# Rebalancing the adaLN modulation columns between the conv-output and first MLP phases, and reordering the layer-norm mean broadcast on TensorE and ScalarE

A Trainium2 kernel in raw Bass, reviewed for correctness before it was run.

## The reference

~~~python
import jax, jax.numpy as jnp
from jax import lax
import numpy as np
D_MODEL = 2048
BATCH = 1
SEQ = 512
DEPTH = 1
N_MIXERS = 4
D_FF = 4 * D_MODEL
EPS = 1e-6
NEG = -1e30
FORCE = 1e30
CONV_WIDTH = 31
NSA_HEADS = 16
NSA_HEAD_DIM = D_MODEL // NSA_HEADS
NSA_KV_GROUPS = 4
NSA_HPG = NSA_HEADS // NSA_KV_GROUPS
CMP_BLOCK = 32
CMP_STRIDE = 16
SEL_BLOCK = 64
SEL_TOPK = 16
WINDOW = 512
NSA_Q_CHUNK = 32
POOL_WINDOWS = (2, 4, 8, 16)
POOL_GROUPS = len(POOL_WINDOWS)
POOL_GROUP_DIM = D_MODEL // POOL_GROUPS
MLA_HEADS = 16
MLA_NOPE_DIM = 128
MLA_ROPE_DIM = 64
MLA_V_DIM = 128
MLA_Q_RANK = 512
MLA_KV_RANK = 256
ROPE_THETA = 10000.0
MLA_Q_CHUNK = 128
N_USES = tuple((DEPTH - m + N_MIXERS - 1) // N_MIXERS for m in range(N_MIXERS))
kernel_name = "hybrid_conv_nsa_pool_mla_trunk"
def rms_norm(x, g):
    xf = x.astype(jnp.float32)
    y = xf * lax.rsqrt(jnp.mean(xf * xf, axis=-1, keepdims=True) + EPS)
    return (y * g.astype(jnp.float32)).astype(x.dtype)
def layer_norm(x, g, b):
    xf = x.astype(jnp.float32)
    mu = jnp.mean(xf, axis=-1, keepdims=True)
    var = jnp.mean(jnp.square(xf - mu), axis=-1, keepdims=True)
    y = (xf - mu) * lax.rsqrt(var + EPS) * g.astype(jnp.float32) + b.astype(jnp.float32)
    return y.astype(x.dtype)
def masked_softmax(s, mask):
    s = jnp.where(mask, s.astype(jnp.float32), NEG)
    m = jnp.max(s, axis=-1, keepdims=True)
    e = jnp.where(mask, jnp.exp(s - m), 0.0)
    return e / jnp.maximum(jnp.sum(e, axis=-1, keepdims=True), 1e-30)
def apply_rope(x, cos, sin):
    x1, x2 = jnp.split(x.astype(jnp.float32), 2, axis=-1)
    return jnp.concatenate([x1 * cos - x2 * sin, x1 * sin + x2 * cos], axis=-1).astype(x.dtype)
def sq_relu_mlp(h, w1, w2):
    return jnp.square(jax.nn.relu(h @ w1)) @ w2
def conformer_conv(h, w_in, b_in, w_dw, b_dw, ln_g, ln_b, w_out, b_out):
    u = h @ w_in + b_in
    a, gt = jnp.split(u, 2, axis=-1)
    u = a * jax.nn.sigmoid(gt)
    u = lax.conv_general_dilated(
        u, w_dw[:, None, :].astype(u.dtype), window_strides=(1,),
        padding=[(CONV_WIDTH - 1, 0)],
        dimension_numbers=('NWC', 'WIO', 'NWC'),
        feature_group_count=D_MODEL) + b_dw
    u = jax.nn.silu(layer_norm(u, ln_g, ln_b))
    return u @ w_out + b_out
def pool_mixer(h, w, b, scale):
    B_, S_, _ = h.shape
    hg = h.astype(jnp.float32).reshape(B_, S_, POOL_GROUPS, POOL_GROUP_DIM)
    c0 = jnp.pad(jnp.cumsum(hg, axis=1), ((0, 0), (1, 0), (0, 0), (0, 0)))
    t = jnp.arange(S_)
    outs = []
    for gi, win in enumerate(POOL_WINDOWS):
        cg = c0[:, :, gi]
        lo = jnp.maximum(t + 1 - win, 0)
        wsum = cg[:, 1:] - cg[:, lo]
        cnt = jnp.minimum(t + 1, win).astype(jnp.float32)
        outs.append(wsum / cnt[None, :, None] - hg[:, :, gi])
    d = jnp.stack(outs, axis=2).astype(h.dtype)
    y = jnp.einsum('bsgc,gcd->bsgd', d, w).reshape(B_, S_, D_MODEL) + b
    return y * scale
def nsa(h, w_q, w_kv_cmp, w_kv_slc, w_kv_win, cmp_pe, cmp_w1, cmp_w2, w_gate, b_gate, w_o):
    B_, S_, _ = h.shape
    G, HG, DH, QC = NSA_KV_GROUPS, NSA_HPG, NSA_HEAD_DIM, NSA_Q_CHUNK
    q = (h @ w_q).reshape(B_, S_, G, HG, DH)
    def kv(w):
        u = (h @ w).reshape(B_, S_, 2, G, DH)
        return u[:, :, 0], u[:, :, 1]
    kc, vc = kv(w_kv_cmp)
    ks, vs = kv(w_kv_slc)
    kw, vw = kv(w_kv_win)
    gates = jax.nn.sigmoid(h @ w_gate + b_gate).reshape(B_, S_, G, HG, 3)
    n_sub = S_ // CMP_STRIDE
    n_cmp = n_sub - 1
    def compress(x, pe, w1, w2):
        sub = x.reshape(B_, n_sub, CMP_STRIDE, G, DH)
        blk = jnp.concatenate([sub[:, :-1], sub[:, 1:]], axis=2)
        hid = jax.nn.silu(jnp.einsum('bjpgc,pcd->bjgd', blk + pe[:, None, :], w1))
        return hid @ w2
    k_cmp = compress(kc, cmp_pe[0], cmp_w1[0], cmp_w2[0])
    v_cmp = compress(vc, cmp_pe[1], cmp_w1[1], cmp_w2[1])
    cmp_end = jnp.arange(n_cmp) * CMP_STRIDE + CMP_BLOCK - 1
    n_sel = S_ // SEL_BLOCK
    ks_blk = jnp.moveaxis(ks.reshape(B_, n_sel, SEL_BLOCK, G, DH), 3, 1)
    vs_blk = jnp.moveaxis(vs.reshape(B_, n_sel, SEL_BLOCK, G, DH), 3, 1)
    n_topk = min(SEL_TOPK, n_sel)
    sub_per_sel = SEL_BLOCK // CMP_STRIDE
    blk_id = jnp.arange(n_sel)
    bi = jnp.arange(B_)[:, None, None, None]
    gi = jnp.arange(G)[None, :, None, None]
    kw_pad = jnp.pad(kw, ((0, 0), (WINDOW, 0), (0, 0), (0, 0)))
    vw_pad = jnp.pad(vw, ((0, 0), (WINDOW, 0), (0, 0), (0, 0)))
    scale = DH ** -0.5
    def chunk(s0):
        t = s0 + jnp.arange(QC)
        qb = lax.dynamic_slice_in_dim(q, s0, QC, axis=1)
        sc = jnp.einsum('bqghd,bjgd->bghqj', qb, k_cmp) * scale
        p_cmp = masked_softmax(sc, cmp_end[None, :] <= t[:, None])
        o_cmp = jnp.einsum('bghqj,bjgd->bqghd', p_cmp.astype(v_cmp.dtype), v_cmp)
        pg = jnp.pad(jnp.sum(p_cmp, axis=2), ((0, 0), (0, 0), (0, 0), (0, 1)))
        sub_score = pg + jnp.pad(pg[..., :-1], ((0, 0), (0, 0), (0, 0), (1, 0)))
        imp = sub_score.reshape(B_, G, QC, n_sel, sub_per_sel).sum(-1)
        cur = t // SEL_BLOCK
        forced = ((blk_id[None, :] == 0) | (blk_id[None, :] == cur[:, None])
                  | (blk_id[None, :] == cur[:, None] - 1))
        future = blk_id[None, :] > cur[:, None]
        imp = jnp.where(forced, FORCE, jnp.where(future, NEG, imp))
        _, idx = lax.top_k(imp, n_topk)
        ksel = ks_blk[bi, gi, idx]
        vsel = vs_blk[bi, gi, idx]
        kpos = idx[..., None] * SEL_BLOCK + jnp.arange(SEL_BLOCK)
        ss = jnp.einsum('bqghd,bgqnld->bghqnl', qb, ksel) * scale
        smask = (kpos <= t[:, None, None]).reshape(B_, G, 1, QC, -1)
        ps = masked_softmax(ss.reshape(B_, G, HG, QC, -1), smask)
        o_sel = jnp.einsum('bghqm,bgqmd->bqghd', ps.astype(vsel.dtype),
                           vsel.reshape(B_, G, QC, -1, DH))
        kwin = lax.dynamic_slice_in_dim(kw_pad, s0, QC + WINDOW, axis=1)
        vwin = lax.dynamic_slice_in_dim(vw_pad, s0, QC + WINDOW, axis=1)
        wpos = s0 - WINDOW + jnp.arange(QC + WINDOW)
        sw = jnp.einsum('bqghd,bkgd->bghqk', qb, kwin) * scale
        wmask = ((wpos[None, :] <= t[:, None]) & (wpos[None, :] > t[:, None] - WINDOW)
                 & (wpos[None, :] >= 0))
        pw = masked_softmax(sw, wmask)
        o_win = jnp.einsum('bghqk,bkgd->bqghd', pw.astype(vwin.dtype), vwin)
        gb = lax.dynamic_slice_in_dim(gates, s0, QC, axis=1)
        o = gb[..., 0:1] * o_cmp + gb[..., 1:2] * o_sel + gb[..., 2:3] * o_win
        return o.reshape(B_, QC, G * HG * DH)
    o = lax.map(chunk, jnp.arange(S_ // QC) * QC)
    o = jnp.moveaxis(o, 0, 1).reshape(B_, S_, NSA_HEADS * DH)
    return o @ w_o
def mla(h, w_dq, q_norm_g, w_uq, w_dkv, kv_norm_g, w_uk, w_uv, w_o):
    B_, S_, _ = h.shape
    H, QC = MLA_HEADS, MLA_Q_CHUNK
    pos = jnp.arange(S_, dtype=jnp.float32)
    inv_freq = ROPE_THETA ** (-jnp.arange(0, MLA_ROPE_DIM, 2, dtype=jnp.float32) / MLA_ROPE_DIM)
    ang = pos[:, None] * inv_freq[None, :]
    cos, sin = jnp.cos(ang), jnp.sin(ang)
    cq = rms_norm(h @ w_dq, q_norm_g)
    qf = (cq @ w_uq).reshape(B_, S_, H, MLA_NOPE_DIM + MLA_ROPE_DIM)
    q_nope = qf[..., :MLA_NOPE_DIM]
    q_rope = apply_rope(qf[..., MLA_NOPE_DIM:], cos[:, None, :], sin[:, None, :])
    kv = h @ w_dkv
    ckv = rms_norm(kv[..., :MLA_KV_RANK], kv_norm_g)
    k_rope = apply_rope(kv[..., MLA_KV_RANK:], cos, sin)
    k_nope = (ckv @ w_uk).reshape(B_, S_, H, MLA_NOPE_DIM)
    v = (ckv @ w_uv).reshape(B_, S_, H, MLA_V_DIM)
    scale = (MLA_NOPE_DIM + MLA_ROPE_DIM) ** -0.5
    kpos = jnp.arange(S_)
    def block(s0):
        qn = lax.dynamic_slice_in_dim(q_nope, s0, QC, axis=1)
        qr = lax.dynamic_slice_in_dim(q_rope, s0, QC, axis=1)
        s = (jnp.einsum('bqhd,bkhd->bhqk', qn, k_nope)
             + jnp.einsum('bqhr,bkr->bhqk', qr, k_rope)) * scale
        mask = kpos[None, :] <= (s0 + jnp.arange(QC))[:, None]
        p = masked_softmax(s, mask).astype(v.dtype)
        return jnp.einsum('bhqk,bkhd->bqhd', p, v)
    o = lax.map(block, jnp.arange(S_ // QC) * QC)
    o = jnp.moveaxis(o, 0, 1).reshape(B_, S_, H * MLA_V_DIM)
    return o @ w_o
def setup_inputs(seed: int = 0) -> dict:
    key = jax.random.key(seed)
    it = iter(jax.random.split(key, 48))
    f32 = jnp.float32
    NA, NB, NC, ND = N_USES
    D, H, DH, G = D_MODEL, NSA_HEADS, NSA_HEAD_DIM, NSA_KV_GROUPS
    def w(shape, fan_in, gain=1.0):
        return jax.random.normal(next(it), shape, f32) * (gain * fan_in ** -0.5)
    def small(shape, s=0.02):
        return jax.random.normal(next(it), shape, f32) * s
    def gain(shape):
        return 1.0 + jax.random.normal(next(it), shape, f32) * 0.05
    return {
        "x": jax.random.normal(next(it), (BATCH, SEQ, D), f32),
        "c": jax.random.normal(next(it), (BATCH, D), f32),
        "ada_w": w((DEPTH, D, 6 * D), D, 0.5),
        "ada_b": small((DEPTH, 6 * D)),
        "norm1_g": gain((DEPTH, D)),
        "norm2_g": gain((DEPTH, D)),
        "mlp_w1": w((DEPTH, D, D_FF), D),
        "mlp_w2": w((DEPTH, D_FF, D), D_FF),
        "final_g": gain((D,)),
        "conv_w_in": w((NA, D, 2 * D), D),
        "conv_b_in": small((NA, 2 * D)),
        "conv_w_dw": w((NA, CONV_WIDTH, D), CONV_WIDTH),
        "conv_b_dw": small((NA, D)),
        "conv_ln_g": gain((NA, D)),
        "conv_ln_b": small((NA, D)),
        "conv_w_out": w((NA, D, D), D),
        "conv_b_out": small((NA, D)),
        "nsa_w_q": w((NB, D, H * DH), D),
        "nsa_w_kv_cmp": w((NB, D, 2 * G * DH), D),
        "nsa_w_kv_slc": w((NB, D, 2 * G * DH), D),
        "nsa_w_kv_win": w((NB, D, 2 * G * DH), D),
        "nsa_cmp_pe": small((NB, 2, CMP_BLOCK, DH), 0.1),
        "nsa_cmp_w1": w((NB, 2, CMP_BLOCK, DH, DH), CMP_BLOCK * DH),
        "nsa_cmp_w2": w((NB, 2, DH, DH), DH),
        "nsa_w_gate": w((NB, D, 3 * H), D),
        "nsa_b_gate": small((NB, 3 * H)),
        "nsa_w_o": w((NB, H * DH, D), H * DH),
        "pool_w": w((NC, POOL_GROUPS, POOL_GROUP_DIM, POOL_GROUP_DIM), POOL_GROUP_DIM),
        "pool_b": small((NC, D)),
        "pool_scale": 1.0 + small((NC, D), 0.1),
        "mla_w_dq": w((ND, D, MLA_Q_RANK), D),
        "mla_q_norm_g": gain((ND, MLA_Q_RANK)),
        "mla_w_uq": w((ND, MLA_Q_RANK, MLA_HEADS * (MLA_NOPE_DIM + MLA_ROPE_DIM)), MLA_Q_RANK),
        "mla_w_dkv": w((ND, D, MLA_KV_RANK + MLA_ROPE_DIM), D),
        "mla_kv_norm_g": gain((ND, MLA_KV_RANK)),
        "mla_w_uk": w((ND, MLA_KV_RANK, MLA_HEADS * MLA_NOPE_DIM), MLA_KV_RANK),
        "mla_w_uv": w((ND, MLA_KV_RANK, MLA_HEADS * MLA_V_DIM), MLA_KV_RANK),
        "mla_w_o": w((ND, MLA_HEADS * MLA_V_DIM, D), MLA_HEADS * MLA_V_DIM),
    }
def reference(x, c, ada_w, ada_b, norm1_g, norm2_g, mlp_w1, mlp_w2, final_g,
              conv_w_in, conv_b_in, conv_w_dw, conv_b_dw, conv_ln_g, conv_ln_b, conv_w_out, conv_b_out,
              nsa_w_q, nsa_w_kv_cmp, nsa_w_kv_slc, nsa_w_kv_win, nsa_cmp_pe, nsa_cmp_w1, nsa_cmp_w2,
              nsa_w_gate, nsa_b_gate, nsa_w_o,
              pool_w, pool_b, pool_scale,
              mla_w_dq, mla_q_norm_g, mla_w_uq, mla_w_dkv, mla_kv_norm_g, mla_w_uk, mla_w_uv, mla_w_o):
    cs = jax.nn.silu(c)
    for i in range(DEPTH):
        kind, u = i % N_MIXERS, i // N_MIXERS
        mod = cs @ ada_w[i] + ada_b[i]
        sh1, sc1, g1, sh2, sc2, g2 = [m[:, None, :] for m in jnp.split(mod, 6, axis=-1)]
        h = rms_norm(x, norm1_g[i]) * (1 + sc1) + sh1
        if kind == 0:
            y = conformer_conv(h, conv_w_in[u], conv_b_in[u], conv_w_dw[u], conv_b_dw[u],
                               conv_ln_g[u], conv_ln_b[u], conv_w_out[u], conv_b_out[u])
        elif kind == 1:
            y = nsa(h, nsa_w_q[u], nsa_w_kv_cmp[u], nsa_w_kv_slc[u], nsa_w_kv_win[u],
                    nsa_cmp_pe[u], nsa_cmp_w1[u], nsa_cmp_w2[u], nsa_w_gate[u], nsa_b_gate[u], nsa_w_o[u])
        elif kind == 2:
            y = pool_mixer(h, pool_w[u], pool_b[u], pool_scale[u])
        else:
            y = mla(h, mla_w_dq[u], mla_q_norm_g[u], mla_w_uq[u], mla_w_dkv[u], mla_kv_norm_g[u],
                    mla_w_uk[u], mla_w_uv[u], mla_w_o[u])
        x = x + g1 * y
        h = rms_norm(x, norm2_g[i]) * (1 + sc2) + sh2
        x = x + g2 * sq_relu_mlp(h, mlp_w1[i], mlp_w2[i])
    return rms_norm(x, final_g)
_drawn_inputs = setup_inputs
def setup_inputs(seed=0):
    import zlib
    import numpy as np
    out = dict(_drawn_inputs(seed))
    spreads = {}
    factors = {'norm1_g': 5.772,
     'conv_b_in': 8.0,
     'conv_b_dw': 8.0,
     'conv_ln_g': 5.117,
     'conv_ln_b': 8.0,
     'conv_b_out': 8.0,
     'norm2_g': 3.304}
    for name, (base, spread) in spreads.items():
        noise = np.random.default_rng([zlib.crc32(name.encode()), seed]).standard_normal(out[name].shape)
        drawn = base * np.exp(spread * noise) if base else spread * noise
        out[name] = __import__('jax').numpy.asarray(drawn.astype(out[name].dtype))
    for name, factor in factors.items():
        out[name] = (out[name] * factor).astype(out[name].dtype)
    return out
~~~

## The kernel before

This version passed the check below.

Parts that the change does not touch are left out, as marked.

~~~python
from contextlib import ExitStack
import numpy as np
import concourse.bass as bass
from concourse import mybir
F32 = mybir.dt.float32
F32R = mybir.dt.float32r
ALU = mybir.AluOpType
ACT = mybir.ActivationFunctionType
ET = mybir.EngineType
P = 128
D = 2048
T = 512
KC = D // P
FF = 4 * D
BLK = 8
NBLK = FF // P // BLK
TAPS = 31
BEGIN = (29, 28)
SIDE = (30, 27, 26, 25, 24, 23)
SIDE_LAST = 5
PE_TAPS = 11
EPS = 1e-6
TILES = 16
U = TILES * P
RAW = 4
WS = 2
ADA0 = 32
ADA0_SLOTS = 4
ADA0_DEEP = 16
ROW = 2 * T
A0, A1, B0, B1, C0, C1 = 0, 8, 32, 40, 48, 56
LO_POOL = B0 + 2
M_G1, M_SC2, M_SH2, M_G2 = 2 * KC, 3 * KC, 4 * KC, 5 * KC
ADA = 6 * KC
ADA_LN = 1
ADA_B0, ADA_B1, ADA_C0 = (0, 0, 1, 1, 3, 3, 3, 3), (1, 2, 3, 3, 3, 3, 3, 2), (3, 2, 2, 2, 2, 2, 0, 0)
ADA_B = 2 * KC
ADA_C = ADA_B + ADA_LN + sum(ADA_B0) + sum(ADA_B1)
G2_LATE = ADA_C + sum(ADA_C0)
SH2_EARLY = ADA_C - M_SH2
QUARTERS = D // T
PAIRS = 7
GATES = (2, 2, 2, 2, 2, 3, 3)
SUB = 4
NSUB = FF // P // SUB
HALF = U // 2
RING = 4
PROD = 7
FORM = SUB // 2 * (T // 2)
SLOTS_U = 2 * 2
LAST_PAIR = 2 * NSUB - 3
LAST_SLOTS = 2 * PROD + (LAST_PAIR - 1) * (SLOTS_U + PROD)
LATE = 14
HALVES = 24
SIDE_AT = {0: 1, 2: 2, 3: 3, 5: 4, 6: 5, 8: 6, 9: 7, 11: 8, 12: 9, 14: 10, 15: 11, 17: 12, 19: 13, 21: 14}
SQUARE_AT = {1: 0, 4: 1, 5: 2, 7: 3, 8: 4, 10: 5, 11: 6, 13: 7, 14: 8, 16: 9, 17: 10, 19: 11, 20: 12, 22: 13}
GLU_AT = {1: (4, 6), 2: (5, 14), 3: (6, 22), 5: (7, 3), 6: (8, 10), 7: (9, 16), 8: (10, 22), 10: (11, 8),
          11: (12, 15), 12: (13, 20)}
FIN_POOL = 11
PLAIN = (4, 6)
SMALL_G1 = 2 * KC + 5 + 2
PARAMS = [("ada_b", ADA), ("norm1_g", KC), ("norm2_g", KC), ("final_g", KC), ("b_in", 2 * KC), ("b_dw", KC),
          ("ln_g", KC), ("ln_b", KC), ("b_out", KC), ("w_dw", KC * TAPS)]
COL, _n = {}, 0
for _name, _w in PARAMS:
    COL[_name] = _n
    _n += _w
NPAR = _n
def trunk_kernel(nc, xT, c, w, ada, par, out):
    x_d = xT.rearrange("(k p) t -> p k t", p=P)
    out_d = out.rearrange("(k p) t -> p k t", p=P)
    with ExitStack() as ctx:
        def sb(name, shape, dt=F32, scope=ctx):
            wide = int(np.prod(shape[1:])) % T == 0
            return scope.enter_context(nc.sbuf_tensor(name, shape, dt, align_bytes=ROW if wide else 32))
        def sem(name):
            return ctx.enter_context(nc.semaphore(name))
        pr = sb("pr", [P, NPAR])
        mod = sb("mod", [P, ADA])
        modb = sb("modb", [P, ADA])
        b1p = sb("b1p", [P, 2 * KC])
        g1b = sb("g1b", [P, KC])
        st = sb("st", [P, 16])
        ones = sb("ones", [P, 1])
        ident = sb("ident", [P, P])
        dump = sb("dump", [P, 1])
        eps = sb("eps", [P, 1])
        with ExitStack() as first:
            sb("hhi_low", [P, KC * T // 2], scope=first)
            ada_h = sb("ada_h", [P, 2, U], scope=first)
        with ExitStack() as last:
            fhi = sb("fhi", [P, SUB * T], F32R, scope=last)
            flo = sb("flo", [P, SUB * T], F32R, scope=last)
        hhi = sb("hhi", [P, KC * T], F32R)
        xb = sb("xb", [P, KC * T])
        with ExitStack() as first:
            sb("hlo_low", [P, KC * T // 2], scope=first)
            ada_l = sb("ada_l", [P, 2, U], scope=first)
        with ExitStack() as last:
            xf = sb("xf", [P, KC * T], scope=last)
        hlo = sb("hlo", [P, KC * T], F32R)
        raw = sb("raw", [P, RAW, U])
        whi = sb("whi", [P, WS, U], F32R)
        wlo = sb("wlo", [P, WS, U], F32R)
        rstd = sb("rstd", [P, T])
        quad = sb("quad", [P, 4 * T])
# ... lines 107 to 119 left out
        ps = ctx.enter_context(nc.psum_tensor("ps", [P, 8, T], F32))
        mu = ssum
        diags = adar[:, 1, 0:PE_TAPS * P]
        side_sum = (pacc[:], tb)
# ... lines 124 to 169 left out
        root_done = sem("root_done")
        spread_done = sem("spread_done")
        rstd_done = sem("rstd_done")
        warm = sem("warm")
        dv = sem("dv")
# ... lines 175 to 252 left out
        def shifts_until(k):
            return next(j + 1 for j in range(8) if k < SH2_EARLY + sum(ADA_C0[:j + 1]))
        def adds_until(c):
            return (len(SIDE) - 1) * c
        SIDE_ADDS = adds_until(KC - 1) + SIDE_LAST - 1
# ... lines 258 to 281 left out
        def total(p, n, lo=0, size=2 * T):
            return xb[:, bass.ds(p * KC * T // 2 + n * 2 * T + lo, size)]
        def sum_of(s, n):
            return sums[(0, 1, 0 if s else 2, 1 if s else 0)[n]].rearrange("p (j t) -> p j t", j=2)
        def parked(v):
            return xb[:, KC * T // 2 + v * T:KC * T // 2 + (v + 1) * T]
        OPERAND = (0, 3, 0, 3, 1, 2, 1)
        TERMS = (None, None, 1, 3, None, 2, 4)
        FORM_ORDER = ((0, 1, 2, 3, 4, 5, 6), (0, 2, 3, 1, 4, 5, 6))
        @block.sync
        def _(sp):
# ... lines 293 to 307 left out
            def load_x(i):
                sp.dma_start(xb[:, 4 * i * T:4 * (i + 1) * T].rearrange("p (k t) -> p k t", t=T),
                             x_d[:, 4 * i:4 * i + 4, :]).then_inc(x_in[i], 16)
            sp.dma_start(csb[0:1, :], c.rearrange("(a n) -> a n", a=1)).then_inc(c_in, 16)
# ... lines 312 to 346 left out
            def x_again(g):
                sp.wait_ge(hf_ready, KC + 4 * g + 4)
                sp.dma_start(xb[:, 4 * g * T:4 * (g + 1) * T].rearrange("p (k t) -> p k t", t=T),
                             x_d[:, 4 * g:4 * g + 4, :]).then_inc(xr_in[g], 16)
            def load_unit_b(q):
# ... lines 352 to 372 left out
            for j in range(8):
                if j:
                    load_unit_b(B0 + 3 + j)
                if 1 <= j <= 4:
                    x_again(j - 1)
                for _ in range(ADA_B0[j]):
                    load_ada_b(a)
                    a += 1
            load_unit_b(B1 + 3)
            for j in range(8):
                for _ in range(ADA_B1[j]):
                    load_ada_b(a)
                    a += 1
                if j < 7:
                    load_unit_b(B1 + j + 4)
            def park(i):
                sp.wait_ge(x1_done, KC)
                sp.dma_start(out_d[:, 4 * i:4 * i + 4, :], xb[:, 4 * i * T:4 * (i + 1) * T].rearrange(
                    "p (k t) -> p k t", t=T)).then_inc(x1_parked, 16)
            def load_set(g):
# ... lines 393 to 409 left out
            for j in range(8):
                if 1 <= j <= 4:
                    load_unit_b(C0 + 3 + j)
                for _ in range(ADA_C0[j]):
                    if a < G2_LATE:
                        load_ada_b(a)
# ... lines 416 to 469 left out
        def _(pe):
# ... lines 471 to 548 left out
                    high(bank, slot, k, ch(hlo, k), False)
                pe.wait_ge(wlo_done, off + (q + 1))
                for k in range(KC):
                    last = low(bank, slot, k, ch(hhi, k), k == KC - 1)
                last.then_inc(unit_done, 1)
            def token_sums(bank, col0, src, start):
                for j in range(T // P):
                    last = pe.matmul(ps[:, bank, col0 + j:col0 + j + 1], src[:, j * P:(j + 1) * P], ones[:],
                                     start=start and j == 0, stop=False, skip_group_check=True)
                return last
            def keep_busy(n, bank, seen=None):
                if seen is not None:
                    pe.wait_ge(whi_done, seen)
                for _ in range(n):
                    pe.matmul(ps[:, bank, :], whi[:, 0, 0:P], whi[:, 0, 0:T], start=True, stop=True,
                              skip_group_check=True)
            def full_sum(bank, src, start):
                return pe.matmul(ps[:, bank, :], ones[:].to_broadcast([P, P]), src, start=start, stop=False,
                                 skip_group_check=True)
            def spread(bank, col0):
                for j in range(T // P):
                    last = pe.matmul(ps[:, bank, j * P:(j + 1) * P], st[:, col0 + j:col0 + j + 1].to_broadcast([P, P]),
                                     ident[:], start=j == 0, stop=False, skip_group_check=True)
                last.then_inc(spread_done, 1)
            pe.wait_ge(ones_set, 1)
            pe.wait_ge(c_in, 16)
            for n in range(D // T):
                pe.matmul(ps[:, n, :], ones[0:1, :].to_broadcast([1, P]), csb[0:1, n * T:(n + 1) * T], start=True,
                          stop=True, skip_group_check=True).then_inc(c_spread, 1)
            for i in range(KC // 2):
                pe.wait_ge(pair_done, i + 1)
                last = pe.matmul(ps[0:1, 6, :], ones[:], x_squares[2 * i % 4][:], start=i == 0, stop=i == KC // 2 - 1,
                                 skip_group_check=True)
                last.then_inc(xsq_used, 1)
            pe.wait_ge(row_copied, 1)
            for j in range(T // P):
                last = pe.matmul(ps[:, 5, j:j + 1], ta[0:1, j * P:(j + 1) * P], ones[0:1, :], start=j == 0,
                                 stop=False, skip_group_check=True)
            last.then_inc(stat_done, 1)
            pe.wait_ge(ident_set, 1)
            pe.wait_ge(root_done, 1)
            spread(7, 8)
            pe.wait_ge(cs_ready, D // T)
            keep_busy(8, 0, 1)
            pe.wait_ge(rstd_done, 1)
            outer_units_first(A0)
            for s in range(2):
                pe.wait_ge(glu_done, s + 1)
                inner_unit(0, 2 * s, A1 + 2 * s)
                inner_unit(1, 2 * s + 1, A1 + 2 * s + 1)
            with loop(ET.PE, 1, 6) as i:
                for s in range(2):
                    pe.wait_ge(glu_done, 2 * i + (3 + s))
                    inner_unit(0, 2 * s, A1 + 2 * s, 4 * i)
                    inner_unit(1, 2 * s + 1, A1 + 2 * s + 1, 4 * i)
            pe.wait_ge(glu_done, KC)
            pe.wait_ge(diag_done, PE_TAPS)
            for j in range(PE_TAPS - 1, -1, -1):
                if j == PE_TAPS - 6:
                    pe.wait_ge(s1_done, KC)
                    token_sums(0, 0, s1, True)
                back = TAPS - 1 - j
                last = pe.matmul(ps[:, 3, back:T], diags[:, j * P:(j + 1) * P], ch(xb, KC - 1, 0, T - back),
                                 start=j == PE_TAPS - 1, stop=False, skip_group_check=True)
            last.then_inc(pe_taps_done, 1)
            pe.wait_ge(s2_done, KC)
            token_sums(1, 0, s2, True)
            full_sum(4, s1[:], True)
            pe.wait_ge(conv_done, KC)
            token_sums(0, 0, ch(xb, KC - 1), False).then_inc(mean_in, 1)
            pe.wait_ge(csq_done, KC)
            token_sums(1, 0, late_squares[1], False).then_inc(ln_used, 1)
            full_sum(4, ch(xb, KC - 1), False).then_inc(spread_done, 1)
            pe.wait_ge(whi_done, B0 + 1)
            keep_busy(1, 6)
            pe.wait_ge(root_done, 2)
            spread(2, 8)
            keep_busy(9, 6)
            pe.wait_ge(rstd_done, 3)
            outer_units(B0, KC)
            for s in range(2):
                pe.wait_ge(x1_done, s + 1)
                inner_unit(s, s, B1 + s)
            with loop(ET.PE, 1, 4) as i:
                for s in range(2):
                    pe.wait_ge(x1_done, 2 * i + (7 + s))
                    inner_unit(s, s, B1 + s, 2 * i)
            pe.wait_ge(ss1_done, KC - 1)
            token_sums(2, 0, ssum, True)
            keep_busy(5, 5, C0)
            pe.wait_ge(x1sq_done, KC)
            token_sums(2, 0, sig, False).then_inc(stat_done, 1)
            keep_busy(2, 5, C0)
            pe.wait_ge(root_done, 3)
            spread(3, 8)
            keep_busy(4, 5, C0 + 1)
            pe.wait_ge(rstd_done, 4)
            outer_units(C0, 2 * KC)
            def hidden_unit(g, v):
                bank = 6 + v
                pe.wait_ge(evac, PROD * (g - 1) + 4)
                for h in range(2):
                    n = unit_at(g, v, h)
                    pe.wait_ge(s_hi, n + 1)
                    for k in range(8):
                        tile = ring(whi, n)[:, k * P:(k + 1) * P]
                        pe.matmul(ps[:, bank, :], tile, ch(hhi, 8 * h + k), start=h == 0 and k == 0, stop=False,
                                  skip_group_check=True)
                        pe.matmul(ps[:, bank, :], tile, ch(hlo, 8 * h + k), start=False, stop=False,
                                  skip_group_check=True)
                    pe.wait_ge(s_lo, n + 1)
                    for k in range(8):
                        last = pe.matmul(ps[:, bank, :], ring(wlo, n)[:, k * P:(k + 1) * P], ch(hhi, 8 * h + k),
                                         start=False, stop=False, skip_group_check=True)
                    last.then_inc(s_mm, 1)
            def product(g, i):
                n, bank = prod_at(g, i), 2 * (i % 4)
                pe.wait_ge(s_hi, n + 1)
                pe.wait_ge(form_lo, PROD * (g // 2) + FORM_ORDER[g > 1].index(i) + 1)
                if g and i < 3:
                    pe.wait_ge(evac, PROD * (g - 1) + 5 + i)
                if g >= 2 and i == 3:
                    pe.wait_ge(relu_done, SUB * (g // 2 - 1) + 2 * (g % 2) + 2)
                if i > 3:
                    pe.wait_ge(evac, PROD * g + i - 3)
                for tt in range(2):
                    for j in range(2):
                        right = ring(whi, n)[:, j * T:(j + 1) * T]
                        pe.matmul(ps[:, bank + tt, :], form(dhi, i, j, tt), right, start=i < 4 and j == 0, stop=False,
                                  skip_group_check=True)
                        pe.matmul(ps[:, bank + tt, :], form(dlo, i, j, tt), right, start=False, stop=False,
                                  skip_group_check=True)
                pe.wait_ge(s_lo, n + 1)
                for tt in range(2):
                    for j in range(2):
                        last = pe.matmul(ps[:, bank + tt, :], form(dhi, i, j, tt), ring(wlo, n)[:, j * T:(j + 1) * T],
                                         start=False, stop=False, skip_group_check=True)
                last.then_inc(s_mm, 1)
            def products(g):
                if g == 0:
                    pe.wait_ge(first_hidden, SUB)
                for i in range(PROD):
                    if g == 0 and 2 <= i < 4:
                        pe.wait_ge(parked_relu, 2 * (i - 1))
                    product(g, i)
# ... lines 694 to 729 left out
            token_sums(0, 0, ssum, True)
            keep_busy(3, 3)
            pe.wait_ge(x2sq_done, KC)
            token_sums(0, 0, ta, False).then_inc(stat_done, 1)
            keep_busy(3, 3)
            pe.wait_ge(root_done, 4)
            spread(1, 8)
            spread(2, 8)
        @block.scalar
        def _(act):
            def split_hi(q, off=0):
                wait_raw(act, q, off)
                if q >= WS:
                    act.wait_ge(unit_done, q - WS + 1 + off)
                act.activation(whi[:, q % WS, :], raw_slot(q), ACT.Copy).then_inc(whi_done, 1)
            def preload(func):
                act.wait_ge(ones_set, 1)
                act.activation(dump[:], ones[:], func).then_inc(warm, 1)
            def root(n, bank):
                act.wait_ge(stat_done, n)
                if n == 1:
                    act.wait_ge(eps_set, 1)
                act.activation(st[:, 4:8], ps[:, bank, 0:4], ACT.Sqrt, scale=1.0 / D, bias=eps[:]).then_inc(var_done, 1)
            def copy_rstd(n, bank):
                act.wait_ge(spread_done, n)
                act.activation(rstd[:], ps[:, bank, :], ACT.Copy).then_inc(rstd_done, 1)
            def h_hi(k, n, src):
                act.wait_ge(hf_ready, n + 1)
                act.activation(ch(hhi, k), src[:], ACT.Copy).then_inc(hhi_done, 1)
            def c_silu(n):
                act.wait_ge(c_spread, n + 1)
                act.activation(csb[:, n * T:(n + 1) * T], ps[:, n, :], ACT.Silu).then_inc(cs_ready, 1)
            def x_square(k):
                act.wait_ge(x_in[k // 4], 16)
                if k >= 4:
                    act.wait_ge(xsq_used, k // 2 - 1)
                act.activation(x_squares[k % 4][:], ch(xb, k), ACT.Square).then_inc(xsq_done, 1)
            c_silu(0)
            for k in range(4):
# ... lines 769 to 774 left out
            act.wait_ge(xsq_used, KC // 2)
            act.activation(ta[0:1, :], ps[0:1, 6, :], ACT.Copy).then_inc(row_copied, 1)
            root(1, 5)
            split_hi(0)
            def scale_shift(k):
                act.wait_ge(ada_used, 2 * k + 1)
                act.activation(modb[:, 2 * k:2 * k + 1], mod[:, 2 * k:2 * k + 1], ACT.Identity,
                               scale=col("norm1_g", k), bias=b1p[:, k:k + 1]).then_inc(small, 1)
                act.wait_ge(ada_used, 2 * k + 2)
                act.activation(modb[:, 2 * k + 1:2 * k + 2], mod[:, 2 * k + 1:2 * k + 2], ACT.Identity,
                               bias=col("ada_b", 2 * k + 1)).then_inc(small, 1)
            def h_first(k):
# ... lines 787 to 790 left out
                if k // 2 in PLAIN[1:]:
                    act.wait_ge(unit_done, PLAIN[0] + 1)
                act.activation(h_of(k)[:], scaled0[k % 2][:], ACT.Identity, scale=modb[:, 2 * k:2 * k + 1],
                               bias=modb[:, 2 * k + 1:2 * k + 2]).then_inc(hf_ready, 1)
                h_hi(k, k, h_of(k))
# ... lines 796 to 808 left out
            def sigmoid(c, bank, n):
                act.wait_ge(glu_done, n)
                act.activation(sig[:], ps[:, bank, :], ACT.Sigmoid, bias=col("b_in", c + KC)).then_inc(sig_done, 1)
            def c_square(c):
                act.wait_ge(conv_done, c + 1)
                if c < LATE:
                    act.wait_ge(s2_done, c + 1)
                out = sq if c < LATE else late_squares[c - LATE]
                act.activation(out[:], ch(xb, c), ACT.Square).then_inc(csq_done, 1)
            def tap(out, c, j, **kw):
                back = TAPS - 1 - j
                return act.activation(out[:, back:T], ch(xb, c, 0, T - back), scale=col("w_dw", c * TAPS + j), **kw)
            def begin_sums(c):
                act.wait_ge(glu_done, c + 1)
                if c < 2:
                    act.wait_ge(acc_clear, 2 * c + 2)
                else:
                    act.wait_ge(conv_done, c - 1)
                for n, j in enumerate(BEGIN):
                    tap(ps[:, 4 + 2 * n + c % 2, :], c, j, func=ACT.Copy).then_inc(acc_set, 1)
            def side_products(c):
                act.wait_ge(glu_done, c + 1)
                if c >= 2:
                    act.wait_ge(conv_done, c - 1)
                if c:
                    act.wait_ge(side_add, adds_until(c))
                tap(side_sum[c % 2], c, SIDE[0], func=ACT.Identity, bias=col("b_dw", c)).then_inc(side_mul, 1)
                for out, j in zip(products, SIDE[1:SIDE_LAST if c == KC - 1 else None]):
                    tap(out, c, j, func=ACT.Copy).then_inc(side_mul, 1)
            def diagonals(j0, j1):
                for j in range(j0, j1):
                    act.activation(diags[:, j * P:(j + 1) * P], ident[:], ACT.Copy,
                                   scale=col("w_dw", (KC - 1) * TAPS + j)).then_inc(diag_done, 1)
            for c in range(3):
                act.wait_ge(bank_done, 2 * c + 2)
                sigmoid(c, 2 * c + 1, c)
            act.wait_ge(unit_done, A1)
            sigmoid(3, 7, 3)
            act.wait_ge(taps_in, 16)
            begin_sums(0)
            split_hi(9)
            act.wait_ge(ada_used, ADA0)
            side_products(0)
            begin_sums(1)
            act.wait_ge(ident_set, 1)
            for i in range(HALVES):
                q, c = A1 + i, 4 + i // 2
                if i % 2 and c < KC - 1:
                    act.wait_ge(unit_done, q + 1)
                    sigmoid(c, 2 * (c % 2) + 1, c)
                if i < HALVES - 1:
                    split_hi(q + 2)
                if i in SIDE_AT:
                    if SIDE_AT[i] >= 2:
                        begin_sums(SIDE_AT[i])
                    side_products(SIDE_AT[i])
                if i in SQUARE_AT:
                    c_square(SQUARE_AT[i])
                if i == HALVES - 2:
                    sigmoid(KC - 1, 2, KC - 1)
                if i == 18:
                    diagonals(0, 6)
                if i == 20:
                    diagonals(6, PE_TAPS)
            c_square(KC - 2)
            begin_sums(KC - 1)
            side_products(KC - 1)
            split_hi(B0 + 1)
            preload(ACT.Sqrt)
            c_square(KC - 1)
            act.wait_ge(ln_var, 1)
            act.activation(st[:, 8:12], st[:, 4:8], ACT.Sqrt).then_inc(root_done, 1)
            act.wait_ge(spread_done, 2)
            act.activation(mu[:], ps[:, 4, :], ACT.Copy, scale=1.0 / D).then_inc(rstd_done, 1)
            preload(ACT.Silu)
            def z_hi(k):
                act.wait_ge(ac, k + 1)
                act.activation(ch(hhi, k), silus[k % 3][:], ACT.Copy).then_inc(hhi_done, 1)
            def z(k):
                if k == 1:
                    z_hi(0)
                if k < KC:
                    act.wait_ge(hf_ready, KC + k + 1)
                    if k >= 3:
                        act.wait_ge(hlo_done, KC + k - 2)
                    act.activation(silus[k % 3][:], normed[k % 2][:], ACT.Silu, scale=col("ln_g", k),
                                   bias=col("ln_b", k)).then_inc(ac, 1)
                if k >= 2:
                    z_hi(k - 1)
            for k in range(7):
                z(k)
            for j in range(7):
                split_hi(B0 + 2 + j)
                for k in range(4 * j + 7, 4 * j + 11):
                    if k <= KC:
                        z(k)
            def bias_x(n):
                act.wait_ge(xr_in[n // 4], 16)
                act.activation(ch(xb, n), ch(xb, n), ACT.Identity, bias=g1b[:, n:n + 1]).then_inc(x1_biased, 1)
            def x1_square(n):
                act.wait_ge(x1_done, n + 1)
                if n >= 2:
                    act.wait_ge(ss1_done, n - 1)
                act.activation(x1_squares[n % 2][:], ch(xb, n), ACT.Square).then_inc(x1sq_done, 1)
            act.wait_ge(small, SMALL_G1 - 2)
            for n in range(8):
                bias_x(n)
            split_hi(B1 + 1)
            for n in range(8):
                x1_square(n)
            act.wait_ge(small, SMALL_G1)
            for n in range(8, KC):
                bias_x(n)
            for j in range(7):
                split_hi(B1 + 2 + j)
                x1_square(8 + j)
            preload(ACT.Sqrt)
            x1_square(KC - 1)
            root(2, 2)
            split_hi(C0 + 1)
            def h2_hi(k):
                if k >= SH2_EARLY:
                    act.wait_ge(small, SMALL_G1 + 3 + shifts_until(k))
                act.wait_ge(hf_ready, 2 * KC + k + 1)
                act.activation(ch(hhi, k), normed2[k % 4][:], ACT.Identity, bias=modb[:, M_SH2 + k:M_SH2 + k + 1]
                               ).then_inc(hhi_done, 1)
            act.wait_ge(small, SMALL_G1 + 3)
            for k in range(4):
                h2_hi(k)
            for j in range(7):
                if j < 6:
                    split_hi(C0 + 2 + j)
                for k in (2 * j + 4, 2 * j + 5):
                    if k < KC:
                        h2_hi(k)
            def unit_hi(g, v, h):
                n = unit_at(g, v, h)
                act.wait_ge(u_in[v], 16 * (g - 1))
                act.wait_ge(s_mm, n - RING + 1)
                act.activation(ring(whi, n), raw[:, 2 + v, h * HALF:(h + 1) * HALF], ACT.Copy).then_inc(s_hi, 1)
            def prod_hi(g, i):
                n = prod_at(g, i)
                act.wait_ge(pset_in[g % 2], 64 * (g // 2 + 1))
                if TERMS[i] is not None:
# ... lines 953 to 955 left out
                else:
                    act.wait_ge(s_mm, n - RING + 1)
                act.activation(product_ring(whi, n), quarter_tiles(g, OPERAND[i]), ACT.Copy).then_inc(s_hi, 1)
            def last_hi(m):
                n, g = LAST_SLOTS + m, LAST_PAIR + 1 + m // 4
# ... lines 961 to 963 left out
                else:
                    act.wait_ge(n_done, 2 * (m - RING) + 2)
                act.activation(ring(whi, n), raw[:, set_slot(g) + m % 4 // 2, m % 2 * HALF:(m % 2 + 1) * HALF], ACT.Copy
                               ).then_inc(s_hi, 1)
            def slot_hi(n):
# ... lines 969 to 978 left out
            def form_part(s, i):
# ... lines 980 to 987 left out
                else:
                    act.wait_ge(form_sum, 4 * s + {1: 3, 2: 1, 3: 2, 5: 4}[i])
                    src = sum_of(s, {1: 2, 2: 0, 3: 1, 5: 3}[i])
                act.activation(form(dhi, i), src, ACT.Copy).then_inc(form_hi, 1)
            def park_relu(v):
                if v < 3:
# ... lines 994 to 1026 left out
            for g in range(2, LAST_PAIR + 1):
# ... lines 1028 to 1044 left out
                if g == LAST_PAIR:
                    for k in range(SUB):
                        act.wait_ge(hid_done, SUB * (NSUB - 2) + k + 1)
                        act.activation(ch(fhi, k), ch(hid, k), ACT.Copy).then_inc(late_hi, 1)
                for i in range(PROD):
                    slot_hi(prod_at(g, i) + RING)
            for m in range(BLK):
# ... lines 1052 to 1054 left out
                for n in (2 * m, 2 * m + 1):
# ... lines 1056 to 1059 left out
                    act.wait_ge(x2sq_done, n + 1)
                    act.activation(ch(xf, n), ch(xf, n), ACT.Copy, scale=col("final_g", n)).then_inc(fg_done, 1)
            root(3, 0)
            copy_rstd(6, 2)
        @block.vector
        def _(dve):
# ... lines 1066 to 1083 left out
            def scale_x(k):
                if k >= 2:
                    dve.wait_ge(hf_ready, k - 1)
                if k == 0:
                    dve.wait_ge(spread_done, 1)
                if k == 1:
                    dve.wait_ge(rstd_done, 1)
                dve.tensor_tensor(scaled0[k % 2][:], ch(xb, k), rstd[:] if k else ps[:, 7, :], ALU.mult
                                  ).then_inc(scaled_done, 1)
            def split_lo(q, off=0):
# ... lines 1094 to 1152 left out
            def glu(c, bank):
                dve.wait_ge(sig_done, c + 1)
                dve.scalar_tensor_tensor(ch(xb, c), ps[:, bank, :], col("b_in", c), sig[:], ALU.add, ALU.mult
                                         ).then_inc(glu_done, 1)
            def conv(c):
# ... lines 1158 to 1161 left out
                for n, j in enumerate(taps):
# ... lines 1163 to 1167 left out
                    out = acc[n % 2][:, back:T]
                    dve.scalar_tensor_tensor(out, ch(xb, c, 0, T - back), col("w_dw", c * TAPS + j), out,
                                             ALU.mult, ALU.add).then_inc(dv, 1)
                    steps[0] += 1
# ... lines 1172 to 1176 left out
                if not shared:
                    dve.tensor_tensor(ch(xb, c), acc[0], part, ALU.add).then_inc(conv_done, 1)
                    return
                back = TAPS - PE_TAPS
                dve.wait_ge(pe_taps_done, 1)
                chain(dve.tensor_tensor(ch(xb, c), acc[0], part, ALU.add))
                dve.tensor_tensor(ch(xb, c, back, T - back), ch(xb, c, back, T - back), ps[:, 3, back:T], ALU.add
                                  ).then_inc(conv_done, 1)
            for c in range(4):
# ... lines 1186 to 1212 left out
            def z(k):
                if k < KC:
                    if k >= 2:
                        dve.wait_ge(hf_ready, KC + k - 1)
                    dve.tensor_tensor(scaled[k % 2][:], ch(xb, k), mu[:], ALU.subtract).then_inc(dv, 1)
                    steps[0] += 1
                lo = k - 3 if k > 3 else 0 if k == 2 else None
                if lo is not None:
                    lo_part(lo, KC + lo, silus[lo % 3])
                if k < KC:
# ... lines 1223 to 1225 left out
                    if k == 0:
                        dve.wait_ge(spread_done, 3)
                    if k == 1:
                        dve.wait_ge(rstd_done, 3)
                    dve.tensor_tensor(normed[k % 2][:], scaled[k % 2][:], rstd[:] if k else ps[:, 2, :], ALU.mult
                                      ).then_inc(hf_ready, 1)
                    if k == 0:
                        dve.tensor_copy(rstd[:], ps[:, 2, :]).then_inc(rstd_done, 1)
            dve.wait_ge(rstd_done, 2)
            def gate1(n0, seen):
                g = slice(M_G1 + n0, M_G1 + n0 + KC // 2)
# ... lines 1237 to 1244 left out
            for j in range(8):
                if j:
                    split_lo(B0 + 1 + j)
                    for k in range(4 * j + 3, min(4 * j + 7, KC + 3)):
                        z(k)
                for _ in range(ADA_B0[j]):
                    ada_reduce(a)
                    a += 1
                    if a == M_G1 + KC // 2:
                        gate1(0, n_small)
            assert n_small + 4 == SMALL_G1
            assert M_G1 + KC // 2 <= a == ADA_B + ADA_LN + sum(ADA_B0)
            def x1(n):
                if n < 7:
# ... lines 1259 to 1261 left out
                dve.wait_ge(x1_biased, n + 1)
                dve.scalar_tensor_tensor(ch(xb, n), ps[:, n if n < 8 else n % 2, :], modb[:, M_G1 + n:M_G1 + n + 1],
                                         ch(xb, n), ALU.mult, ALU.add).then_inc(x1_done, 1)
            for n in range(8):
                x1(n)
# ... lines 1267 to 1269 left out
            for j in range(8):
                if j == 7:
                    add_squares(KC - 2, ss1_done, x1sq_done, x1_squares[KC % 2])
                for _ in range(ADA_B1[j]):
                    ada_reduce(a)
                    a += 1
# ... lines 1276 to 1298 left out
            def h2(k):
                if k >= 4:
                    dve.wait_ge(hlo_done, 2 * KC + k - 3)
                dve.scalar_tensor_tensor(normed2[k % 4][:], ch(xb, k), modb[:, M_SC2 + k:M_SC2 + k + 1],
                                         rstd[:] if k else ps[:, 3, :], ALU.mult, ALU.mult).then_inc(hf_ready, 1)
            def h2_lo(k):
                dve.wait_ge(hhi_done, 2 * KC + k + 1)
                dve.scalar_tensor_tensor(ch(hlo, k), normed2[k % 4][:], modb[:, M_SH2 + k:M_SH2 + k + 1],
                                         f(ch(hhi, k)), ALU.add, ALU.subtract).then_inc(hlo_done, 1)
            dve.wait_ge(spread_done, 4)
            for k in range(4):
                h2(k)
                if k == 0:
                    dve.tensor_copy(rstd[:], ps[:, 3, :]).then_inc(rstd_done, 1)
                    dve.wait_ge(rstd_done, 4)
                else:
                    h2_lo(k - 1)
            split_lo(C0 + 1)
            for j in range(8):
# ... lines 1318 to 1325 left out
                a0 = a
                for _ in range(ADA_C0[j]):
                    ada_reduce(a)
                    a += 1
# ... lines 1330 to 1501 left out
            dve.wait_ge(fg_done, KC)
            dve.wait_ge(spread_done, 5)
            for n in range(FIN_POOL):
                dve.tensor_tensor(ch(xf, n), ch(xf, n), ps[:, 1, :], ALU.mult).then_inc(fin_dve, 1)
        @block.gpsimd
        def _(pool):
# ... lines 1508 to 1511 left out
            def c_sums(c):
                pool.wait_ge(conv_done, c + 1)
                pool.wait_ge(s1_done, c + 1)
                pool.tensor_tensor(s1[:], s1[:], ch(xb, c), ALU.add).then_inc(s1_done, 1)
                pool.wait_ge(csq_done, c + 1)
                pool.wait_ge(s2_done, c + 1)
# ... lines 1518 to 1557 left out
            pool.wait_ge(fg_done, KC)
            pool.wait_ge(rstd_done, 5)
            for n in range(FIN_POOL, KC):
                pool.tensor_tensor(ch(xf, n), ch(xf, n), rstd[:], ALU.mult).then_inc(fin_pool, 1)
# ... lines 1562 to 1585 left out
def kernel(x, c, ada_w, ada_b, norm1_g, norm2_g, mlp_w1, mlp_w2, final_g, conv_w_in, conv_b_in, conv_w_dw,
# ... lines 1587 to 1608 left out
    aps = {n: nc.dram_tensor(n, a.shape, F32, kind="ExternalInput").ap() for n, a in arrays.items()}
    out = nc.dram_tensor("out", (D, T), F32, kind="ExternalOutput").ap()
# ... lines 1611 to 1615 left out
~~~

## The change

The change shortens two transitions of the trunk. One modulation column moves from the end of the B1 phase to the sixth step of the C0 phase, so the second RMS norm can start sooner while the total of reduced columns stays the same. At the layer norm, the all-partition sum of the conv output is issued as soon as the last channel chunk exists. ScalarE therefore copies the mean while VectorE still works on the variance, and two more filler matmuls keep TensorE busy until the root arrives.

~~~diff
--- before.py
+++ after.py
@@ -32,9 +32,9 @@
 LO_POOL = B0 + 2
 M_G1, M_SC2, M_SH2, M_G2 = 2 * KC, 3 * KC, 4 * KC, 5 * KC
 ADA = 6 * KC
 ADA_LN = 1
-ADA_B0, ADA_B1, ADA_C0 = (0, 0, 1, 1, 3, 3, 3, 3), (1, 2, 3, 3, 3, 3, 3, 2), (3, 2, 2, 2, 2, 2, 0, 0)
+ADA_B0, ADA_B1, ADA_C0 = (0, 0, 1, 1, 3, 3, 3, 3), (1, 2, 3, 3, 3, 3, 3, 1), (3, 2, 2, 2, 2, 3, 0, 0)
 ADA_B = 2 * KC
 ADA_C = ADA_B + ADA_LN + sum(ADA_B0) + sum(ADA_B1)
 G2_LATE = ADA_C + sum(ADA_C0)
 SH2_EARLY = ADA_C - M_SH2
@@ -615,13 +615,13 @@
             token_sums(1, 0, s2, True)
             full_sum(4, s1[:], True)
             pe.wait_ge(conv_done, KC)
             token_sums(0, 0, ch(xb, KC - 1), False).then_inc(mean_in, 1)
+            full_sum(4, ch(xb, KC - 1), False).then_inc(spread_done, 1)
             pe.wait_ge(csq_done, KC)
             token_sums(1, 0, late_squares[1], False).then_inc(ln_used, 1)
-            full_sum(4, ch(xb, KC - 1), False).then_inc(spread_done, 1)
             pe.wait_ge(whi_done, B0 + 1)
-            keep_busy(1, 6)
+            keep_busy(3, 6)
             pe.wait_ge(root_done, 2)
             spread(2, 8)
             keep_busy(9, 6)
             pe.wait_ge(rstd_done, 3)
@@ -875,12 +875,12 @@
             side_products(KC - 1)
             split_hi(B0 + 1)
             preload(ACT.Sqrt)
             c_square(KC - 1)
+            act.wait_ge(spread_done, 2)
+            act.activation(mu[:], ps[:, 4, :], ACT.Copy, scale=1.0 / D).then_inc(rstd_done, 1)
             act.wait_ge(ln_var, 1)
             act.activation(st[:, 8:12], st[:, 4:8], ACT.Sqrt).then_inc(root_done, 1)
-            act.wait_ge(spread_done, 2)
-            act.activation(mu[:], ps[:, 4, :], ACT.Copy, scale=1.0 / D).then_inc(rstd_done, 1)
             preload(ACT.Silu)
             def z_hi(k):
                 act.wait_ge(ac, k + 1)
                 act.activation(ch(hhi, k), silus[k % 3][:], ACT.Copy).then_inc(hhi_done, 1)
~~~

## The check

The check is the build for the chip, then a run in the instruction-level simulator with its race detector on. The run must end, and the outputs must be finite and agree with the reference within bounds. The ways it can end:

A. it passes
B. a data race: two accesses to the same memory (SBUF, PSUM or DRAM) that nothing orders, a PSUM bank conflict among them
C. a semaphore race: a wait that different increments can meet, or an increment or clear that is not ordered with a wait and can change what the wait sees
D. deadlock or hang: instructions wait on each other for ever, whether the build finds the cycle, the simulator stops, or the run times out
E. NaN or inf turns up in an output or on the way
F. wrong values: finite, but they differ from the reference by more than the check allows
G. a read of memory that was never written or still holds another tile's data, or an access out of bounds
H. the build refuses the kernel: no space, an operand or instruction that the hardware rules do not allow, or a check of the builder such as low-precision accumulation
I. the chip stops the program with an error

## The review, before the run

**Layer-norm reorder, counts.** `spread_done` still reaches 1 from `spread(7, 8)`, 2 from `full_sum(4, ch(xb, KC - 1), False)` and 3 from `spread(2, 8)`. The moved `full_sum` needs only `conv_done` at KC, which was waited on just above it.

ScalarE issues `c_square(KC - 1)` before its new `act.wait_ge(spread_done, 2)`. TensorE signals 2 before it waits for `csq_done`, so there is no cycle. `rstd_done` still reaches 2 from the mean copy. `root_done` 2 now follows it in the same queue, and nothing in the mean copy depends on that root.

**Layer-norm reorder, PSUM.** The sum in bank 4 is started by `full_sum(4, s1[:], True)` and finished by the moved call. The token sums between them are in bank 0, so no start flag clears another group's bits. The Trainium skill's PSUM page makes a collision a matter of bank and quadrant. ScalarE reads bank 4 while TensorE writes banks 1 and 6, which is safe. `keep_busy(3, 6)` only lengthens existing use of bank 6.

**Layer-norm reorder, SBUF.** `mu` is `ssum`, and it is now written before `ln_var` and possibly before the token sums of `late_squares[1]` finish. This can be a race if `ssum` shares bytes with that square or another live buffer. Those allocations are not shown, so a small risk remains.

**Column totals.** `ADA_B0` sums to 14, `ADA_B1` goes from 20 to 19, and `ADA_C0` from 13 to 14. `ADA_C` = 32+1+14+19 = 66, where it was 67. `G2_LATE` stays at 80 = `M_G2`. All sc2 columns (48 to 63) are still reduced before C0. The loads use the same tuples, so they stay in step.

**Derived constant, the least trusted place.** `SH2_EARLY = ADA_C - M_SH2` falls from 67-64 = 3 to 66-64 = 2. Only shift columns 0 and 1 now exist before the C0 loop.

- ScalarE runs `for k in range(4): h2_hi(k)`. For k = 2 the test `k >= SH2_EARLY` is now true.
- `shifts_until(2)` is 1, because 2 < 2 + 3. The wait becomes `small >= SMALL_G1 + 4`.
- That fourth step stands for the first C0 batch, columns 66 to 68. `mod` column 66 comes from `ada_reduce(a)` under `for _ in range(ADA_C0[j])` at j = 0 in the VectorE block.
- Before that loop VectorE runs its prologue: `h2(k)`, then `h2_lo(k - 1)` for k = 1, 2, 3. The last call is `h2_lo(2)`, which waits `hhi_done >= 2 * KC + 3` = 35.
- `hhi_done` has 16 from the first norm, 16 from the conv activation, and one for each `h2_hi`. Value 35 is `h2_hi(2)` itself.

So VectorE stands in `h2_lo(2)` for ScalarE's `h2_hi(2)`. ScalarE stands there for a shift that needs VectorE's reduction after the prologue. Both queues are in order, and no visible ScalarE code raises `small` here. If GpSimd made the add, it would still need that reduction.

TensorE then stalls in `outer_units(C0, 2 * KC)` for the later `hhi_done` counts. With the old value of 3, the prologue's h2_lo(0), h2_lo(1) and h2_lo(2) used exactly the three early shifts. There was no slack to give away.

**Other failures.** Values, shapes and dtypes are unchanged. A hidden assert on the early count could stop the build first, but none is visible.

A 3%, B 4%, C 1%, D 88%, E 0%, F 1%, G 1%, H 2%, I 0%.
Forecast: D

## The result

The version deadlocked.

~~~text
DeadlockException: Deadlock detected!
simulate(): machine quiescent with 52 timeline(s) still parked — deadlock:
  core 0 I-10189: parked on SemWait { wait: SyncWait { sync_type: semaphore, id: 150, ant_name: Some("small"), wait_mode: sem_ge_imm, wait_value: Some(43), wait_reg: None }, receive_overhead_ns: 4 }
  core 0 I-13388: parked on SemWait { wait: SyncWait { sync_type: semaphore, id: 166, ant_name: Some("hhi_done"), wait_mode: sem_ge_imm, wait_value: Some(35), wait_reg: None }, receive_overhead_ns: 7 }
  core 0 I-13390: parked on DeviceAcquire { device: Engine { engine: DVE, component: WAIT_STAGE }, role: OTHER, parts: DeviceParts { mask: 65535, mode: 0 } }
  core 0 I-13392: parked on DeviceAcquire { device: Engine { engine: DVE, component: WAIT_STAGE }, role: OTHER, parts: DeviceParts { mask: 65535, mode: 0 } }
  core 0 I-13394: parked on DeviceAcquire { device: Engine { engine: DVE, component: WAIT_STAGE }, role: OTHER, parts: DeviceParts { mask: 65535, mode: 0 } }
  core 0 I-13396: parked on DeviceAcquire { device: Engine { engine: DVE, component: WAIT_STAGE }, role: OTHER, parts: DeviceParts { mask: 65535, mode: 0 } }
  core 0 I-13398: parked on DeviceAcquire { device: Engine { engine: DVE, component: WAIT_STAGE }, role: OTHER, parts: DeviceParts { mask: 65535, mode: 0 } }
  core 0 I-13400: parked on DeviceAcquire { device: Engine { engine: DVE, component: WAIT_STAGE }, role: OTHER, parts: DeviceParts { mask: 65535, mode: 0 } }
  core 0 I-13402: parked on DeviceAcquire { device: Engine { engine: DVE, component: WAIT_STAGE }, role: OTHER, parts: DeviceParts { mask: 65535, mode: 0 } }
  core 0 I-13404: parked on DeviceAcquire { device: Engine { engine: DVE, component: WAIT_STAGE }, role: OTHER, parts: DeviceParts { mask: 65535, mode: 0 } }
  core 0 I-13412: parked on DeviceAcquire { device: Engine { engine: DVE, component: ISSUE_QUEUE }, role: OTHER, parts: DeviceParts { mask: 65535, mode: 0 } }
  core 0 I-15850: parked on SemWait { wait: SyncWait { sync_type: semaphore, id: 193, ant_name: Some("s_lo"), wait_mode: sem_ge_imm, wait_value: Some(8), wait_reg: None }, receive_overhead_ns: 8 }
  core 0 I-2365: parked on DeviceAcquire { device: Engine { engine: PE, component: WAIT_STAGE }, role: OTHER, parts: DeviceParts { mask: 65535, mode: 0 } }
  core 0 I-2365: parked on SemWait { wait: SyncWait { sync_type: semaphore, id: 166, ant_name: Some("hhi_done"), wait_mode: sem_ge_imm, wait_value: Some(35), wait_reg: None }, receive_overhead_ns: 29 }
  core 0 I-2366: parked on DeviceA
~~~

## The repair

A later version passed the same check. Against the failing version:

~~~diff
--- before.py
+++ after.py
@@ -27,19 +27,19 @@
 ADA0 = 32
 ADA0_SLOTS = 4
 ADA0_DEEP = 16
 ROW = 2 * T
 A0, A1, B0, B1, C0, C1 = 0, 8, 32, 40, 48, 56
 LO_POOL = B0 + 2
 M_G1, M_SC2, M_SH2, M_G2 = 2 * KC, 3 * KC, 4 * KC, 5 * KC
 ADA = 6 * KC
 ADA_LN = 1
-ADA_B0, ADA_B1, ADA_C0 = (0, 0, 1, 1, 3, 3, 3, 3), (1, 2, 3, 3, 3, 3, 3, 1), (3, 2, 2, 2, 2, 3, 0, 0)
+ADA_B0, ADA_B1, ADA_C0 = (0, 0, 1, 1, 3, 3, 3, 3), (1, 3, 3, 3, 3, 3, 3, 1), (3, 2, 2, 2, 2, 2, 0, 0)
 ADA_B = 2 * KC
 ADA_C = ADA_B + ADA_LN + sum(ADA_B0) + sum(ADA_B1)
 G2_LATE = ADA_C + sum(ADA_C0)
 SH2_EARLY = ADA_C - M_SH2
 QUARTERS = D // T
 PAIRS = 7
 GATES = (2, 2, 2, 2, 2, 3, 3)
 SUB = 4
 NSUB = FF // P // SUB
~~~

## Why

The fault is in `ADA_B1`, whose last entry went from 2 to 1, with the column made up at the sixth entry of `ADA_C0`. The change keeps the grand total: `G2_LATE` is 80 before and after. It does not keep the boundary between the two tuples. `ADA_C = ADA_B + ADA_LN + sum(ADA_B0) + sum(ADA_B1)` was 32 + 1 + 14 + 20 = 67 and becomes 66. `SH2_EARLY = ADA_C - M_SH2` therefore falls from 3 to 2.

ScalarE's order at the start of C0 is `act.wait_ge(small, SMALL_G1 + 3)`, then `h2_hi(0)` to `h2_hi(3)`. In `h2_hi(2)` the test `k >= SH2_EARLY` is now true. `SMALL_G1` is 32 + 5 + 2 = 39 and `shifts_until(2)` is 1, so the wait is `small` >= 43. That is the value on I-10189.

VectorE's order there is `h2(0)`, the copy to `rstd`, `h2(1)`, `h2_lo(0)`, `h2(2)`, `h2_lo(1)`, `h2(3)`, `h2_lo(2)`, then `split_lo(C0 + 1)`. Only after that comes the C0 loop with `ada_reduce(a)`. `h2_lo(2)` waits for `hhi_done` >= 2 * 16 + 2 + 1 = 35, the value on I-13388.

When the cycle closes, `hhi_done` holds 16 + 16 + 2 = 34: the two earlier norms, `h2_hi(0)` and `h2_hi(1)`. The 35th increment is that of `h2_hi(2)`, which stands behind `small` >= 43. The first C0 batch, which that count stands for, needs reductions that come after `h2_lo(2)` in VectorE's queue. ScalarE waits for VectorE and VectorE for ScalarE. The entries parked for the DVE wait stage and issue queue fit work queued behind I-13388. The wait for 35 on I-2365 fits `outer_units(C0, 2 * KC)` on TensorE.

With `SH2_EARLY` at 3 the first late wait falls on `h2_hi(3)`. VectorE's prologue stops at `h2_lo(2)`, so it reaches the C0 loop. The head of that loop is left out, but since the version before passed, the first batch must come there before `h2_lo(3)`.

The repair changes one line. `ADA_B1` becomes `(1, 3, 3, 3, 3, 3, 3, 1)`, sum 20, and `ADA_C0` returns to `(3, 2, 2, 2, 2, 2, 0, 0)`, sum 13. `ADA_C` is 67 and `SH2_EARLY` 3 again. The last B1 step still holds only one column, because the displaced one moves to the second B1 step and no longer crosses into C0. This cures the cycle: column 66 is again reduced before C0.

The moved `full_sum(4, ch(xb, KC - 1), False)`, the earlier copy to `mu` and `keep_busy(3, 6)` have nothing to do with the hang. The repair leaves them as they are, and the repaired version passed.

Not settled: the lines that raise `small` for the C0 batches are among those left out, so the exact releasing instruction is inferred. The engine and code behind the `s_lo` wait of I-15850 are not identified, and the printed message is cut off.

## On a chip

The cycle is in the program's own semaphore waits, so a chip would be expected to hang at the same place until the execution timeout; not run. This rests on the code and on the Trainium skill's page on debugging hangs, which lists an unsatisfiable set of semaphore waits among the causes of a kernel hang.

## The review in hindsight

The review was right, in both the letter and the place. The deciding step was to recompute the derived constant, "`SH2_EARLY = ADA_C - M_SH2` falls from 67-64 = 3 to 66-64 = 2", and not to stop at the unchanged total of 80 columns. It then set the two queues side by side in code order and found that `hhi_done` value 35 "is `h2_hi(2)` itself".

Both values it worked out appear in the message. `hhi_done` 35 is there directly, and `SMALL_G1 + 4` is 43.

It also cleared the layer-norm reorder on counts and bank use, and kept a small race chance because the allocation of `ssum` was not visible. The repair keeps that reorder and passed, which agrees.

## What to carry to other kernels

When work is moved between two phases, recompute every constant derived from the phase boundary, even if the grand total is unchanged. Then find each condition that compares an index with such a constant and see which trip now takes the new branch. For that trip, write both engines' in-order queues side by side and check that the producer does not stand behind a wait on the consumer. Moving work within one phase leaves the boundary alone, which is what the repair amounts to when set against the version before the change. Counts per step, such as those that `shifts_until` reads, still need the same check.
